# A change to a kernel

A Trainium2 kernel in Tile. Each change is traced through the code before it is run; then its result is given, and at the end why.

## The inputs

From the reference program:

~~~python
D_MODEL = 1024
BATCH = 1
SEQ = 2048
DEPTH = 1
CHUNK = 64
D_MIX = D_MODEL
D_SSM = D_MIX // 2
D_ATT = D_MIX - D_SSM
SSM_GROUP = 16
N_SSM_GROUPS = D_SSM // SSM_GROUP
SSM_STATE = 64
HEAD_DIM = 64
N_HEADS = D_ATT // HEAD_DIM
LEFT_CHUNKS = 8
BAND = (LEFT_CHUNKS + 1) * CHUNK
MAX_REL = 128
D_FF = -(-8 * D_MODEL // (3 * 256)) * 256
D_IN = D_SSM + 3 * D_ATT
EPS = 1e-6
DT_MIN = 1e-3
DT_MAX = 1e-1
kernel_name = "hymba_s5_chunked_attention_block"
_drawn_inputs = setup_inputs
def setup_inputs(seed: int = 0) -> dict:
    key = jax.random.key(seed)
    ks = jax.random.split(key, 24)
    f32 = jnp.float32
    L, G, P, H = DEPTH, N_SSM_GROUPS, SSM_STATE, SSM_GROUP
    def nrm(k, shape, scale):
        return jax.random.normal(k, shape, f32) * scale
    def gain(k, n):
        return 1.0 + 0.05 * jax.random.normal(k, (L, n), f32)
    lam_re = -0.5 + 0.01 * jax.random.normal(ks[3], (L, G, P), f32)
    lam_im = math.pi * jnp.arange(P, dtype=f32)[None, None, :] + 0.01 * jax.random.normal(ks[4], (L, G, P), f32)
    log_dt = jax.random.uniform(ks[5], (L, G), f32, math.log(DT_MIN), math.log(DT_MAX))
    return {
        "x": jax.random.normal(ks[0], (BATCH, SEQ, D_MODEL), f32),
        "norm_mix_g": gain(ks[1], D_MODEL),
        "w_in": nrm(ks[2], (L, D_MODEL, D_IN), D_MODEL ** -0.5),
        "ssm_lam_re": lam_re,
        "ssm_lam_im": lam_im,
        "ssm_log_dt": log_dt,
        "ssm_b_re": nrm(ks[6], (L, G, P, H), (2.0 * H) ** -0.5),
        "ssm_b_im": nrm(ks[7], (L, G, P, H), (2.0 * H) ** -0.5),
        "ssm_c_re": nrm(ks[8], (L, G, H, P), (2.0 * P) ** -0.5),
        "ssm_c_im": nrm(ks[9], (L, G, H, P), (2.0 * P) ** -0.5),
        "ssm_d": nrm(ks[10], (L, G, H), 1.0),
        "ssm_w_glu": nrm(ks[11], (L, D_SSM, D_SSM), D_SSM ** -0.5),
        "ssm_b_glu": nrm(ks[12], (L, D_SSM), 0.02),
        "attn_rel_bias": nrm(ks[13], (L, N_HEADS, 2 * MAX_REL + 1), 0.5),
        "norm_ssm_out_g": gain(ks[14], D_SSM),
        "norm_att_out_g": gain(ks[15], D_ATT),
        "w_out": nrm(ks[16], (L, D_MIX, D_MODEL), D_MIX ** -0.5),
        "norm_ffn_g": gain(ks[17], D_MODEL),
        "w_gate": nrm(ks[18], (L, D_MODEL, D_FF), D_MODEL ** -0.5),
        "w_up": nrm(ks[19], (L, D_MODEL, D_FF), D_MODEL ** -0.5),
        "w_down": nrm(ks[20], (L, D_FF, D_MODEL), D_FF ** -0.5),
        "norm_final_g": 1.0 + 0.05 * jax.random.normal(ks[21], (D_MODEL,), f32),
    }
def setup_inputs(seed=0):
    import zlib
    import numpy as np
    out = dict(_drawn_inputs(seed))
    spreads = {}
    factors = {'ssm_lam_re': 200.0,
     'ssm_b_glu': 8.0,
     'ssm_lam_im': 35.184,
     'ssm_log_dt': 40.232,
     'ssm_b_re': 49.168,
     'ssm_b_im': 49.328,
     'ssm_c_re': 49.432,
     'ssm_c_im': 49.312}
    for name, (base, spread) in spreads.items():
        noise = np.random.default_rng([zlib.crc32(name.encode()), seed]).standard_normal(out[name].shape)
        drawn = base * np.exp(spread * noise) if base else spread * noise
        out[name] = __import__('jax').numpy.asarray(drawn.astype(out[name].dtype))
    for name, factor in factors.items():
        out[name] = (out[name] * factor).astype(out[name].dtype)
    return out
~~~

## The kernel

This version passes the check below.

~~~python
import math
from contextlib import ExitStack
import concourse.bass as bass
import concourse.tile as tile
from concourse import mybir
from concourse.masks import make_identity
F32 = mybir.dt.float32
F32R = mybir.dt.float32r
I32 = mybir.dt.int32
AF = mybir.ActivationFunctionType
ALU = mybir.AluOpType
AX = mybir.AxisListType
P = 128
SEQ, D = 2048, 1024
KT = D // P
DS = 512
NG, CH, NS = 32, 16, 64
NPR = NG // 2
L = 8
NC = SEQ // L
GB, GP = 4, 2
H, HD = 8, 64
SB = 512
NSB = SEQ // SB
FF = 2816
NF = FF // P
HALF = 1024
EPS = 1e-6
LAG = 2
HTS = 9, 5
SW = 15
CUT = -5, -1, 3, 7, 13, 18, 23
ORDER = "tsprf"
PINS = ("tensor",)
YL, YX = 8, 9
X1B = 6
MAGIC = 12582912.0
class Ordered:
    def __init__(self, tc, eng):
        self._tc, self._eng = tc, eng
    def __getattr__(self, name):
        f = getattr(self._eng, name)
        return lambda *a, **b: self._tc.keep_in_program_order(f(*a, **b))
class Engines:
    def __init__(self, tc, names):
        self.sync = tc.nc.sync
        for n in ("tensor", "vector", "scalar", "gpsimd"):
            e = getattr(tc.nc, n)
            setattr(self, n, Ordered(tc, e) if n in names else e)
class K:
    def __init__(self, tc, io):
        self.tc, self.nc, self.io = tc, tc.nc, io
        self.n = 0
        self.te = Ordered(tc, tc.nc.tensor)
    def t(self, pool, tag, shape, dt=F32, **kw):
        self.n += 1
        return pool.tile(list(shape), dt, tag=tag, name=f"{tag}_{self.n}", **kw)
def f32(ap):
    return ap.bitcast(F32)
def newton(k, pool, ps, n, w):
    V = k.nc.vector
    v, f, y, o = (k.t(pool, t, [P, w]) for t in ("nv", "nf", "ny", "no"))
    V.tensor_scalar(v[:], ps, 1.0 / n, EPS, op0=ALU.mult, op1=ALU.add)
    V.tensor_copy(f[:], v[:].bitcast(I32))
    V.tensor_scalar(f[:], f[:], -0.5, 1597463007.0, op0=ALU.mult, op1=ALU.add)
    V.tensor_copy(y[:].bitcast(I32), f[:])
    V.tensor_scalar(v[:], v[:], -0.5, None, op0=ALU.mult)
    for a, b in ((y, o), (o, y), (y, o)):
        V.tensor_tensor(f[:], a[:], a[:], op=ALU.mult)
        V.tensor_tensor(f[:], f[:], v[:], op=ALU.mult)
        V.scalar_tensor_tensor(b[:], f[:], 1.5, a[:], op0=ALU.add, op1=ALU.mult)
    return o
def tok_sums(k, te, ps, c, sq):
    for i in range(4):
        te.matmul(ps[:, c + i : c + i + 1], sq[:, i * P : (i + 1) * P], k.ones[:], start=True, stop=True)
def spread(k, te, pb, o, c):
    for i in range(4):
        te.matmul(pb[:, i * P : (i + 1) * P], o[:, c + i : c + i + 1].to_broadcast([P, P]), k.ident[:], start=True, stop=True)
def rstd_steps(k, te, psum, pool, tag, sq, n, out):
    nt = out.shape[-1] // P
    ps = k.t(psum, *tag)
    for i in range(nt):
        te.matmul(ps[:, i : i + 1], sq[:, i * P : (i + 1) * P], k.ones[:], start=True, stop=True)
    o = newton(k, pool, ps[:, :nt], n, nt)
    yield
    pb = k.t(psum, *tag)
    for i in range(nt):
        te.matmul(pb[:, i * P : (i + 1) * P], o[:, i : i + 1].to_broadcast([P, P]), k.ident[:], start=True, stop=True)
    k.nc.scalar.copy(out, pb[:, : nt * P])
    yield
def mm3(te, out, whi, wlo, xhi, xlo, first, last):
    te.matmul(out, whi, xhi, start=first, stop=False)
    te.matmul(out, whi, xlo, start=False, stop=False)
    te.matmul(out, wlo, xhi, start=False, stop=last)
def split(k, hi, lo, raw, lo_eng=None, nc=None):
    nc = nc or k.nc
    nc.scalar.copy(hi, raw)
    (lo_eng or nc.gpsimd).tensor_tensor(lo, raw, f32(hi), op=ALU.subtract)
def ssm_prologue(k, ident, psum, S):
    tc, nc, io = k.tc, k.nc, k.io
    V = nc.vector
    with tc.tile_pool(name="pro", bufs=1) as p:
        lr, li, ld = (k.t(p, n, [P, NPR]) for n in ("lr", "li", "ld"))
        nc.sync.dma_start(lr[:], io["lam_re"])
        nc.sync.dma_start(li[:], io["lam_im"])
        nc.sync.dma_start(ld[:], io["log_dt"])
        br, bi, cr, ci = (k.t(p, n, [P, NPR, CH]) for n in ("br", "bi", "cr", "ci"))
        nc.sync.dma_start(br[:], io["b_re"])
        nc.sync.dma_start(bi[:], io["b_im"])
        nc.sync.dma_start(cr[:], io["c_re"])
        nc.sync.dma_start(ci[:], io["c_im"])
        ddt = k.t(p, "ddt", [CH, NG])
        nc.sync.dma_start(ddt[:], io["ssm_d"])
        cnt = [0]
        def sm(dt=F32):
            cnt[0] += 1
            return k.t(p, f"s{cnt[0]}", [P, NPR], dt)
        def ts(in0, s1, s2=None, op0=ALU.mult, op1=ALU.add):
            o = sm()
            if s2 is None:
                V.tensor_scalar(o[:], in0[:], s1, None, op0=op0)
            else:
                V.tensor_scalar(o[:], in0[:], s1, s2, op0=op0, op1=op1)
            return o
        def tt(a, b, op):
            o = sm()
            V.tensor_tensor(o[:], a[:], b[:], op=op)
            return o
        def stt(a, s, b, op0, op1):
            o = sm()
            V.scalar_tensor_tensor(o[:], a[:], s, b[:], op0=op0, op1=op1)
            return o
        def rnd(a, s):
            m = ts(a, s, MAGIC, ALU.mult, ALU.add)
            return ts(m, MAGIC, None, ALU.subtract)
        def poly(r, cs):
            o = ts(r, cs[0], cs[1])
            for c in cs[2:]:
                o = tt(o, r, ALU.mult)
                o = ts(o, c, None, ALU.add)
            return o
        def pow2(kk):
            f = ts(kk, 127.0, 8388608.0, ALU.add, ALU.mult)
            i = sm(I32)
            V.tensor_copy(i[:], f[:])
            return i
        def exp_(x):
            x = ts(x, -104.0, 89.0, ALU.max, ALU.min)
            kk = rnd(x, 1.4426950408889634)
            r = stt(kk, -0.693359375, x, ALU.mult, ALU.add)
            r = stt(kk, 2.12194440e-4, r, ALU.mult, ALU.add)
            e = poly(r, [1 / 5040, 1 / 720, 1 / 120, 1 / 24, 1 / 6, 0.5, 1.0, 1.0])
            k1 = ts(kk, -100.0, 100.0, ALU.max, ALU.min)
            k2 = tt(kk, k1, ALU.subtract)
            a, b = pow2(k1), pow2(k2)
            o = sm()
            V.tensor_tensor(o[:], e[:], f32(a[:]), op=ALU.mult)
            o2 = sm()
            V.tensor_tensor(o2[:], o[:], f32(b[:]), op=ALU.mult)
            return o2
        dt = exp_(ld)
        zr, zi = tt(lr, dt, ALU.mult), tt(li, dt, ALU.mult)
        er = exp_(zr)
        kk = rnd(zi, 2.0 / math.pi)
        r = stt(kk, -1.5703125, zi, ALU.mult, ALU.add)
        r = stt(kk, -4.837512969970703125e-4, r, ALU.mult, ALU.add)
        r = stt(kk, -7.54978995489188216e-8, r, ALU.mult, ALU.add)
        r2 = tt(r, r, ALU.mult)
        sp = poly(r2, [2.7557319e-6, -1.9841270e-4, 8.3333333e-3, -1.6666667e-1])
        sp = tt(sp, r2, ALU.mult)
        sn = stt(sp, 1.0, r, ALU.mult, ALU.mult)
        sn = tt(sn, r, ALU.add)
        cp = poly(r2, [-2.7557319e-7, 2.4801587e-5, -1.3888889e-3, 4.1666667e-2])
        cp = tt(cp, r2, ALU.mult)
        cp = tt(cp, r2, ALU.mult)
        cs = stt(r2, -0.5, cp, ALU.mult, ALU.add)
        cs = ts(cs, 1.0, None, ALU.add)
        k4 = rnd(kk, 0.25)
        m = stt(k4, -4.0, kk, ALU.mult, ALU.add)
        m2 = tt(m, m, ALU.mult)
        cm = ts(m2, -1.0, 7.0, ALU.mult, ALU.add)
        cm = tt(cm, m2, ALU.mult)
        cm = ts(cm, -1.0 / 6.0, 1.0, ALU.mult, ALU.add)
        sm_ = ts(m2, -1.0, 4.0, ALU.mult, ALU.add)
        sm_ = tt(sm_, m, ALU.mult)
        sm_ = ts(sm_, 1.0 / 3.0, None, ALU.mult)
        cosv = tt(tt(cs, cm, ALU.mult), tt(sn, sm_, ALU.mult), ALU.subtract)
        sinv = tt(tt(sn, cm, ALU.mult), tt(cs, sm_, ALU.mult), ALU.add)
        ar, ai = tt(er, cosv, ALU.mult), tt(er, sinv, ALU.mult)
        den = tt(tt(lr, lr, ALU.mult), tt(li, li, ALU.mult), ALU.add)
        rden = sm()
        V.reciprocal(rden[:], den[:])
        a1 = ts(ar, 1.0, None, ALU.subtract)
        fr = tt(tt(tt(a1, lr, ALU.mult), tt(ai, li, ALU.mult), ALU.add), rden, ALU.mult)
        fi = tt(tt(tt(ai, lr, ALU.mult), tt(a1, li, ALU.mult), ALU.subtract), rden, ALU.mult)
        def cmul(our, oui, xr, xi, yr, yi, shape, neg=False):
            n = math.prod(shape)
            def v(tag):
                a = k.t(p, tag, [P, 576])[:, :n]
                if len(shape) == 3:
                    return a.rearrange("p (a b c) -> p a b c", a=shape[0], b=shape[1])
                return a.rearrange("p (a b) -> p a b", a=shape[0])
            t1, t2 = v("cm1"), v("cm2")
            V.tensor_tensor(t1, xr, yr, op=ALU.mult)
            V.tensor_tensor(t2, xi, yi, op=ALU.mult)
            V.tensor_tensor(our, t1, t2, op=ALU.subtract)
            t1, t2 = v("cm1"), v("cm2")
            V.tensor_tensor(t1, xr, yi, op=ALU.mult)
            V.tensor_tensor(t2, xi, yr, op=ALU.mult)
            if neg:
                V.scalar_tensor_tensor(oui, t1, -1.0, t2, op0=ALU.mult, op1=ALU.subtract)
            else:
                V.tensor_tensor(oui, t1, t2, op=ALU.add)
        def transposes(b_, wt):
            bst = k.t(p, "bst", [P, 8, 2, NS], bufs=2)
            for q in range(4):
                ps = k.t(psum, "pp", [P, 512])[:].rearrange("p (a b) -> p a b", a=4)
                for c in range(2):
                    k.te.transpose(ps[:, c, :], wt[c][:, q].rearrange("p j c -> p (j c)"), ident[:])
                nc.scalar.copy(bst[:, 2 * q : 2 * q + 2].rearrange("p g c n -> p c g n"), ps[:, :2].rearrange("p c (g n) -> p c g n", g=2))
                if q % 2:
                    yield
            nc.sync.dma_start(S["bst"][b_], bst[:].rearrange("p g c n -> p (g c n)"))
        bbr, bbi = k.t(p, "bbr", [P, NPR, CH]), k.t(p, "bbi", [P, NPR, CH])
        def bc(a, n):
            return a.unsqueeze(2).to_broadcast([P, NPR, n])
        cmul(bbr[:], bbi[:], bc(fr[:], CH), bc(fi[:], CH), br[:], bi[:], [NPR, CH])
        pr, pi = k.t(p, "pr", [P, NPR, 9]), k.t(p, "pi", [P, NPR, 9])
        V.memset(pr[:, :, 0:1], 1.0)
        V.memset(pi[:, :, 0:1], 0.0)
        V.tensor_copy(pr[:, :, 1:2], ar[:].unsqueeze(2))
        V.tensor_copy(pi[:, :, 1:2], ai[:].unsqueeze(2))
        def extend(tr, ti, base, n):
            def b(a):
                return a[:, :, base : base + 1].to_broadcast([P, NPR, n])
            o = 1 if tr.shape[2] == 9 else 0
            cmul(tr[:, :, base + 1 : base + 1 + n], ti[:, :, base + 1 : base + 1 + n],
                 tr[:, :, o : o + n], ti[:, :, o : o + n], b(tr), b(ti), [NPR, n])
        extend(pr, pi, 1, 1)
        extend(pr, pi, 2, 2)
        extend(pr, pi, 4, 4)
        prr, pir = k.t(p, "prr", [P, NPR, L]), k.t(p, "pir", [P, NPR, L])
        for e in range(L):
            V.tensor_copy(prr[:, :, e : e + 1], pr[:, :, L - 1 - e : L - e])
            V.tensor_copy(pir[:, :, e : e + 1], pi[:, :, L - 1 - e : L - e])
        a8 = S["a8"]
        V.tensor_copy(a8[:, 0, :, 0:1], pr[:, :, 8:9])
        V.tensor_copy(a8[:, 1, :, 0:1], pi[:, :, 8:9])
        for b_ in (0, 1, 3):
            extend(a8[:, 0], a8[:, 1], b_, b_ + 1)
        V.tensor_copy(a8[:, :, :, 8:9], a8[:, :, :, 7:8])
        for b_ in (0, 1, 3):
            extend(a8[:, 0, :, 8:], a8[:, 1, :, 8:], b_, b_ + 1)
        for n, e in enumerate((0, 7, 15)):
            V.tensor_scalar(S["sw"][:, n, 0, :], a8[:, 1, :, e], -1.0, None, op0=ALU.mult)
            V.tensor_copy(S["sw"][:, n, 1, :], a8[:, 1, :, e])
        def pc(a, qs, n):
            return a[:, qs, :n].unsqueeze(3).to_broadcast([P, 4, n, CH])
        def cc(a, qs, n):
            return a[:, qs].unsqueeze(2).to_broadcast([P, 4, n, CH])
        for g2 in range(2):
            for c, bt in ((0, bbr), (1, bbi)):
                nc.sync.dma_start(S["bb"][:, g2, c].rearrange("q n m -> n q m"), bt[g2 * NS : (g2 + 1) * NS])
        wts = []
        for b_ in range(4):
            qs = slice(4 * b_, 4 * b_ + 4)
            vt = [k.t(p, f"v{i}", [P, 4, 9, CH], bufs=2) for i in range(2)]
            cmul(vt[0][:], vt[1][:], pc(pr, qs, 9), pc(pi, qs, 9), cc(cr, qs, 9), cc(ci, qs, 9), [4, 9, CH], neg=True)
            for g2 in range(2):
                for c in range(2):
                    nc.sync.dma_start(S["v"][qs, g2, c].rearrange("q n m -> n q m"),
                                      vt[c][g2 * NS : (g2 + 1) * NS].rearrange("n q k c -> n q (k c)"))
            if b_:
                yield
        for b_ in range(4):
            qs = slice(4 * b_, 4 * b_ + 4)
            wt = [k.t(p, f"wt{i}", [P, 4, L, CH], bufs=4) for i in range(2)]
            cmul(wt[0][:], wt[1][:], pc(prr, qs, L), pc(pir, qs, L), cc(bbr, qs, L), cc(bbi, qs, L), [4, L, CH])
            wts.append(wt)
        kt = k.t(p, "kt", [CH, 8, P], bufs=2)
        nc.gpsimd.memset(kt[:], 0.0)
        for b_ in range(4):
            nc.sync.dma_start(S["kt"][:, 8 * b_ : 8 * b_ + 8, 0], kt[:])
        bb = k.t(p, "bbg", [P, NG, CH])
        nc.sync.dma_start(bb[:], S["bb"].rearrange("q g c n m -> (c n) (q g) m"))
        dm = k.t(p, "dm", [CH, NG, CH])
        V.tensor_tensor(dm[:], ident[:CH, :CH].unsqueeze(1).to_broadcast([CH, NG, CH]),
                        ddt[:].unsqueeze(2).to_broadcast([CH, NG, CH]), op=ALU.mult)
        for b_ in range(4):
            gs = slice(8 * b_, 8 * b_ + 8)
            vg = k.t(p, "vg", [P, 8, 9 * CH], bufs=2)
            nc.sync.dma_start(vg[:], S["v"].rearrange("q g c n m -> (c n) (q g) m")[:, gs])
            kt = k.t(p, "kt", [CH, 8, P], bufs=2)
            if b_ == 0:
                yield
            for g0 in (0, 4):
                ps = k.t(psum, "pp", [P, 512])[:].rearrange("p (a b) -> p a b", a=4)
                for g in range(4):
                    k.te.matmul(ps[:CH, g, :], bb[:, 8 * b_ + g0 + g, :], vg[:, g0 + g, : 8 * CH], start=True, stop=True)
                nc.scalar.copy(kt[:, g0 : g0 + 4, :], ps[:CH])
                yield
            V.tensor_tensor(kt[:, :, :CH], kt[:, :, :CH], dm[:, gs], op=ALU.add)
            nc.sync.dma_start(S["kt"][:, gs, 1], kt[:])
        for b_ in range(4):
            yield from transposes(b_, wts[b_])
def u_phase(k, ident, S):
    tc, nc, io = k.tc, k.nc, k.io
    with ExitStack() as cx:
        p1 = cx.enter_context(tc.tile_pool(name="u1", bufs=1))
        p2 = cx.enter_context(tc.tile_pool(name="u2", bufs=2))
        p3 = cx.enter_context(tc.tile_pool(name="u3", bufs=4))
        psum = cx.enter_context(tc.tile_pool(name="ups", bufs=6, space=bass.MemoryType.PSUM))
        psum2 = cx.enter_context(tc.tile_pool(name="ups2", bufs=2, space=bass.MemoryType.PSUM))
        wh, wl = k.t(p1, "wuh", [P, KT, DS], F32R), k.t(p1, "wul", [P, KT, DS], F32R)
        rsn = S["rsn"][:].rearrange("p (c j) -> p j c", j=L)
        te = k.te
        X, ST = {}, {}
        def prep(b, each=None):
            acc = k.t(p2, "acc", [P, 512])
            X[b] = []
            for q in range(KT):
                if b == 0:
                    raw = k.t(p2, "raw", [P, DS])
                    nc.sync.dma_start(raw[:], io["w_in"][q * P : (q + 1) * P, :DS])
                    nc.scalar.activation(wh[:, q, :], raw[:], AF.Copy, scale=k.gm[:, q : q + 1])
                    nc.vector.scalar_tensor_tensor(wl[:, q, :], raw[:], k.gm[:, q : q + 1], f32(wh[:, q, :]),
                                                   op0=ALU.mult, op1=ALU.subtract)
                xt = k.t(p3, "xt", [P, 512])
                nc.sync.dma_start(xt[:], io["xp"][q * P : (q + 1) * P, 2 * b : 2 * b + 2, :].rearrange("p j c -> p (j c)"))
                hi, lo = k.t(p2, f"hi{q}", [P, 512], F32R), k.t(p2, f"lo{q}", [P, 512], F32R)
                nc.scalar.copy(hi[:], xt[:])
                nc.vector.tensor_tensor(lo[:], xt[:], f32(hi[:]), op=ALU.subtract)
                X[b].append((hi, lo))
                sq = acc if q == 0 else k.t(p2, "sq", [P, 512])
                nc.scalar.activation(sq[:], xt[:], AF.Square)
                if q:
                    nc.gpsimd.tensor_tensor(acc[:], acc[:], sq[:], op=ALU.add)
                if each:
                    each(q)
            ST[b] = acc
        def mm(b, f, ps, q):
            fs = slice(f * P, (f + 1) * P)
            mm3(te, ps[:], wh[:, q, fs], wl[:, q, fs], X[b][q][0][:], X[b][q][1][:], q == 0, q == KT - 1)
        def sums(b):
            ps = k.t(psum2, "pp", [P, 512])
            tok_sums(k, te, ps, 0, ST[b])
            with tc.high_priority():
                ST[b] = newton(k, p2, ps[:, :4], D, 4)
        def spread_(b):
            ps = k.t(psum2, "pp", [P, 512])
            spread(k, te, ps, ST[b], 0)
            nc.scalar.copy(rsn[:, 2 * b : 2 * b + 2, :], ps[:].rearrange("p (j c) -> p j c", j=2))
        def evac(b, f, ps):
            us = k.t(p2, "us", [P, 2, NC])
            nc.vector.tensor_tensor(us[:], ps[:].rearrange("p (j c) -> p j c", j=2), rsn[:, 2 * b : 2 * b + 2, :], op=ALU.mult)
            nc.sync.dma_start(S["u"][f * P : (f + 1) * P, 2 * b : 2 * b + 2, :], us[:])
        def group(b, f):
            ps = k.t(psum, "ps", [P, 512])
            for q in range(KT):
                mm(b, f, ps, q)
            return ps
        def finish(b, pss):
            with tc.high_priority():
                spread_(b)
                for f in range(4):
                    evac(b, f, pss[f])
        pss = [k.t(psum, "ps", [P, 512]) for _ in range(4)]
        def first(q):
            for f in range(4):
                mm(0, f, pss[f], q)
        pro = ssm_prologue(k, ident, psum2, S)
        prep(0, first)
        next(pro)
        sums(0)
        held = pss
        for b in range(1, 4):
            prep(b)
            next(pro)
            now = [group(b, 0)]
            finish(b - 1, held)
            now += [group(b, 1), group(b, 2)]
            sums(b)
            held = now + [group(b, 3)]
        next(pro)
        finish(3, held)
        for _ in pro:
            pass
def ssm_unit(k, p, psum, S, b):
    nc = k.an
    F = GB * CH
    U = k.t(p, "U", [P, GB, NC])
    for j in range(L):
        nc.sync.dma_start(U[j * CH : (j + 1) * CH], S["u"][b * F : (b + 1) * F, j, :].rearrange("(g c) t -> c g t", c=CH))
    gs = slice(GB * b, GB * b + GB)
    bst = k.t(p, "Bst", [P, GB, P])
    nc.sync.dma_start(bst[:].rearrange("p g m -> p (g m)"), S["bst"][b // 2][:, (b % 2) * GB * P : (b % 2 + 1) * GB * P])
    tm = k.t(p, "Tm", [P, GB, P])
    for i in range(L):
        nc.sync.dma_start(tm[i * CH : (i + 1) * CH], S["kt"].rearrange("c g a m -> c g (a m)")[:, gs, P - CH * i : 2 * P - CH * i])
    vm = k.t(p, "Vm", [P, GB, P])
    nc.sync.dma_start(vm[:], S["v"].rearrange("q g c n m -> (c n) (q g) m")[:, gs, CH:])
    for _ in range(YL):
        yield
    X = k.t(p, "X", [P, 2, GP, NC])
    for q in range(GP):
        ps = k.t(psum, "pj", [P, 2, NC], bufs=2)
        for g2 in range(2):
            nc.tensor.matmul(ps[:, g2, :], bst[:, 2 * q + g2, :], U[:, 2 * q + g2, :], start=True, stop=True)
        for g2 in range(2):
            for c in range(2):
                nc.scalar.copy(X[g2 * NS : (g2 + 1) * NS, c, q, :], ps[c * NS : (c + 1) * NS, g2, :])
        yield
    a8 = S["a8"]
    qs = slice(GP * b, GP * b + GP)
    Xk = X[:].rearrange("p r q (k s) -> p r q k s", s=8)
    Xe = Xk[:, :, :, :, 7].rearrange("p r q (a b) -> p r q a b", b=8)
    def step(dst, src, e, n):
        ar = a8[:, 0, qs, (0, 7, 15)[e]].unsqueeze(1).to_broadcast([P, 2, GP]).unsqueeze(3).to_broadcast([P, 2, GP, n])
        aw = S["sw"][:, e, :, qs].unsqueeze(3).to_broadcast([P, 2, GP, n])
        t = k.t(p, "st1", [P, 2, GP, NC // 8])
        t2 = k.t(p, "st2", [P, 2, GP, NC // 8])
        nc.vector.tensor_tensor(t[:, :, :, :n], src, ar, op=ALU.mult)
        nc.vector.tensor_tensor(t2[:, :, :, :n], src[:, ::-1], aw, op=ALU.mult)
        nc.vector.tensor_tensor(dst, dst, t[:, :, :, :n], op=ALU.add)
        nc.vector.tensor_tensor(dst, dst, t2[:, :, :, :n], op=ALU.add)
    def carry(dst, end, i0, n):
        for c in range(2):
            for e in range(2):
                t = k.t(p, "fx", [P, GP, NC // 8, 7])[:, :, :n]
                pw = a8[:, c if e == 0 else 1 - c, qs, i0 : i0 + 7].unsqueeze(2).to_broadcast([P, GP, n, 7])
                nc.vector.tensor_tensor(t, end[:, e].unsqueeze(3).to_broadcast([P, GP, n, 7]), pw, op=ALU.mult)
                nc.vector.tensor_tensor(dst[:, c], dst[:, c], t, op=ALU.subtract if e == 1 and c == 0 else ALU.add)
            yield
    for s in range(1, 8):
        step(Xk[:, :, :, :, s], Xk[:, :, :, :, s - 1], 0, NC // 8)
        yield
    for b_ in range(1, 8):
        step(Xe[:, :, :, :, b_], Xe[:, :, :, :, b_ - 1], 1, 4)
        yield
    for a in range(1, 4):
        step(Xe[:, :, :, a : a + 1, 7], Xe[:, :, :, a - 1 : a, 7], 2, 1)
        yield
    yield from carry(Xe[:, :, :, 1:, :7], Xe[:, :, :, :3, 7], 8, 3)
    yield from carry(Xk[:, :, :, 1:, :7], Xk[:, :, :, : NC // 8 - 1, 7], 0, NC // 8 - 1)
    XG = k.t(p, "XG", [P, GB, NC])
    XGv = XG[:].rearrange("p (q g) c -> p q g c", g=2)
    nc.gpsimd.memset(XG[:, :, 0:1], 0.0)
    for g2 in range(2):
        for c in range(2):
            nc.sync.dma_start(XGv[c * NS : (c + 1) * NS, :, g2, 1:], X[g2 * NS : (g2 + 1) * NS, c, :, : NC - 1])
    for _ in range(YX):
        yield
    Y = k.t(p, "X", [P, GB, NC])
    for q in range(GP):
        ps = k.t(psum, "pj", [P, 2, NC], bufs=2)
        for g2 in range(2):
            g = 2 * q + g2
            nc.tensor.matmul(ps[:, g2, :], tm[:, g, :], U[:, g, :], start=True, stop=False)
            nc.tensor.matmul(ps[:, g2, :], vm[:, g, :], XG[:, g, :], start=False, stop=True)
        nc.scalar.copy(Y[:, 2 * q : 2 * q + 2, :], ps[:])
        if q == GP - 1:
            for j in range(L):
                nc.sync.dma_start(S["y"][b * F : (b + 1) * F, j, :].rearrange("(g c) t -> c g t", c=CH), Y[j * CH : (j + 1) * CH])
        yield
SSM_N = YL + GP + 7 + 7 + 3 + 4 + YX + GP
class Unit:
    def __init__(self, gen, n, s0, s1, pre=0):
        self.gen, self.n, self.s0, self.s1, self.pre, self.done = gen, n, s0, s1, pre, 0
    def advance(self, s):
        if s < self.s0 - self.pre:
            return
        want = 1
        if s >= self.s0:
            want += -(-(self.n - 1) * (s - self.s0 + 1) // (self.s1 - self.s0))
        if s >= self.s1 - 1:
            want = self.n + 1
        while self.done < want:
            self.done += 1
            if next(self.gen, self) is self:
                self.done = 1 << 30
def att_phase(k, ident, S):
    tc, nc, io = k.tc, k.an, k.io
    with ExitStack() as cx:
        aw = cx.enter_context(tc.tile_pool(name="aw", bufs=1))
        aa = cx.enter_context(tc.tile_pool(name="aa", bufs=1))
        pv = cx.enter_context(tc.tile_pool(name="av", bufs=8))
        sp = cx.enter_context(tc.tile_pool(name="ssm", bufs=1))
        psum = cx.enter_context(tc.tile_pool(name="aps", bufs=1, space=bass.MemoryType.PSUM))
        psum2 = cx.enter_context(tc.tile_pool(name="aps2", bufs=1, space=bass.MemoryType.PSUM))
        hT, vts, qk = {}, {}, {}
        def load_w(src, f):
            raw = k.t(aw, "raw", [P, 1024], bufs=2)
            nc.sync.dma_start(raw[:].rearrange("p (q f) -> p q f", f=f), src.rearrange("(q p) f -> p q f", p=P))
            wh, wl = k.t(aw, "wh", [P, 1024], F32R, bufs=4), k.t(aw, "wl", [P, 1024], F32R, bufs=4)
            split(k, wh[:], wl[:], raw[:], nc.gpsimd, nc)
            return wh, wl
        def hT_unit(sb):
            hT[sb] = hi, lo = [[k.t(aw, f"{n}{q}", [P, SB], F32R) for q in range(KT)] for n in ("hi", "lo")]
            ts = slice(sb * SB, (sb + 1) * SB)
            xts = []
            def load(q):
                xts.append(k.t(aw, "xt", [P, SB], bufs=3))
                nc.sync.dma_start(xts[q][:], io["xt"][q * P : (q + 1) * P, ts])
            for q in range(2):
                load(q)
            for q in range(KT):
                yield
                if q + 2 < KT:
                    load(q + 2)
                xt = xts[q]
                nc.vector.scalar_tensor_tensor(xt[:], xt[:], k.gm[:, q : q + 1], S["rsn"][:, ts], op0=ALU.mult, op1=ALU.mult)
                nc.scalar.copy(hi[q][:], xt[:])
                nc.gpsimd.tensor_tensor(lo[q][:], xt[:], f32(hi[q][:]), op=ALU.subtract)
            yield
        HT_N = 2 + KT
        def qk_unit(sb, pr):
            ws = [load_w(io["w_in"][:, c0 : c0 + P], P) for c0 in (DS + pr * P, 2 * DS + pr * P)]
            yield
            hi, lo = hT[sb]
            ts = [(k.t(aa, "q2h", [P, SB], F32R, bufs=3), k.t(aa, "q2l", [P, SB], F32R, bufs=3), k.t(aa, "k2", [P, 2 * SB], F32R, bufs=3)) for _ in range(2)]
            qk[sb, pr] = ts
            if sb > 0:
                for hh in range(2):
                    nc.sync.dma_start(f32(ts[hh][2][:, :SB]), S["k"][(sb - 1) % 2, 2 * pr + hh])
            for c in range(2):
                ps = k.t(psum, "pf", [P, 512], bufs=2)
                wh, wl = ws[c]
                for q in range(KT):
                    cs = slice(q * P, (q + 1) * P)
                    mm3(nc.tensor, ps[:], wh[:, cs], wl[:, cs], hi[q][:], lo[q][:], q == 0, q == KT - 1)
                    if q < KT - 1:
                        yield
                for hh in range(2):
                    q2h, q2l, k2 = ts[hh]
                    a = slice(hh * 64, hh * 64 + 64)
                    o = slice(64 - hh * 64, 128 - hh * 64)
                    if c == 0:
                        nc.scalar.activation(q2h[a, :], ps[a, :], AF.Copy, scale=-0.125)
                        nc.vector.scalar_tensor_tensor(q2l[a, :], ps[a, :], -0.125, f32(q2h[a, :]), op0=ALU.mult, op1=ALU.subtract)
                        nc.sync.dma_start(f32(q2h[o, :]), f32(q2h[a, :]))
                        nc.sync.dma_start(f32(q2l[o, :]), f32(q2l[a, :]))
                    else:
                        nc.scalar.copy(k2[a, SB:], ps[a, :])
                        nc.vector.tensor_tensor(k2[o, SB:], ps[a, :], f32(k2[a, SB:]), op=ALU.subtract)
                        if sb < NSB - 1:
                            nc.sync.dma_start(S["k"][sb % 2, 2 * pr + hh], f32(k2[:, SB:]))
                yield
        QK_N = 1 + 2 * KT
        def v_unit(sb, fh):
            for i in range(4):
                vts[4 * sb + i, fh] = k.t(pv, f"v{fh}", [P, H // 2, 2 * HD], F32R)
            c0 = 3 * DS + fh * 256
            ws = [load_w(io["w_in"][r * 512 : (r + 1) * 512, c0 : c0 + 256], 256) for r in range(2)]
            yield
            hi, lo = hT[sb]
            for i in range(4):
                ps = k.t(psum, "pf", [P, 256], bufs=2)
                ic = slice(i * P, (i + 1) * P)
                for q in range(KT):
                    cs = slice((q % 4) * 256, (q % 4 + 1) * 256)
                    wh, wl = (w[:, cs] for w in ws[q // 4])
                    nc.tensor.matmul(ps[:], hi[q][:, ic], wh, start=q == 0, stop=False)
                    nc.tensor.matmul(ps[:], hi[q][:, ic], wl, start=False, stop=False)
                    nc.tensor.matmul(ps[:], lo[q][:, ic], wh, start=False, stop=q == KT - 1)
                    if q % 2 and q < KT - 1:
                        yield
                vt = vts[4 * sb + i, fh]
                pv3 = ps[:].rearrange("p (h d) -> p h d", h=4)
                nc.scalar.copy(vt[:, :, :HD], pv3)
                nc.vector.tensor_tensor(vt[:, :, HD:], pv3, f32(vt[:, :, :HD]), op=ALU.subtract)
                yield
        V_N = 1 + 4 * 4
        class Head:
            pass
        def scores(st):
            sb, pr, hh, qp = st
            h = 2 * pr + hh
            if qp == 0:
                hd = st_head[sb, h] = Head()
                hd.nb = k.t(aa, "nb", [P, 640], bufs=2)
                nc.sync.dma_start(hd.nb[:], bass.AP(S["nb"].tensor, S["nb"].offset + h * 768 + 1, [[1, P], [1, 640]]))
                nc.gpsimd.memset(hd.nb[0:64, 0:64], 1e30)
                nc.gpsimd.memset(hd.nb[64:128, 576:640], 1e30)
                hd.s = {}
                hd.p = None
            hd = st_head[sb, h]
            q2h, q2l, k2 = qk[sb, pr][hh]
            k0 = max(qp, 4) if sb == 0 else qp
            nk = (qp + 5 - k0) * P
            half = nk // 2 if nk > 512 else nk
            nch = nk // half
            ps = k.t(psum2, "sc", [P, 2, 512])
            for c in range(nch):
                cols = slice(k0 * P + c * half, k0 * P + (c + 1) * half)
                for n, q2 in ((0, q2h), (1, q2l)):
                    nc.tensor.matmul(ps[:, c, :half], q2[:, qp * P : (qp + 1) * P], k2[:, cols], start=n == 0, stop=n == 1)
            s = k.t(aa, "s", [P, 640], bufs=4)
            mn, sm, rs = (k.t(aa, n, [P, 1], bufs=4) for n in ("mn", "sm", "rs"))
            nc.vector.tensor_tensor_reduce(
                s[:, :nk].rearrange("p (a b) -> p a b", a=nch), ps[:, :nch, :half],
                hd.nb[:, nk - 1 :: -1].rearrange("p (a b) -> p a b", a=nch), 1.0, 3e38, ALU.add, ALU.min, mn[:])
            nc.scalar.activation(s[:, :nk], s[:, :nk], AF.Exp, bias=mn[:], scale=-1.0, accum_out=sm[:])
            hd.s[qp] = s, k0, nk, sm, rs
        def norm(st):
            s, k0, nk, sm, rs = st_head[st[0], 2 * st[1] + st[2]].s[st[3]]
            nc.vector.reciprocal(rs[:], sm[:])
            nc.gpsimd.tensor_scalar(s[:, :nk], s[:, :nk], rs[:], 1.0, op0=ALU.mult, op1=ALU.mult)
        def transp(st):
            sb, pr, hh, qp = st
            hd = st_head[sb, 2 * pr + hh]
            if qp == 0:
                hd.p = k.t(aa, "pth", [P, 5, 4, P], F32R), k.t(aa, "ptl", [P, 5, 4, P], F32R)
            pth, ptl = hd.p
            s, k0 = hd.s.pop(qp)[:2]
            pt = k.t(psum, "pt", [P, 5, P], bufs=1)
            for kb in range(k0, qp + 5):
                nc.tensor.transpose(pt[:, kb % 5, :], s[:, (kb - k0) * P : (kb - k0 + 1) * P], ident[:])
            runs = [(0, 5)] if sb else ([(4, 5)] if qp == 0 else [(4, 5), (0, qp)])
            for a, b in runs:
                nc.scalar.copy(pth[:, a:b, qp, :], pt[:, a:b, :])
                nc.vector.tensor_tensor(ptl[:, a:b, qp, :], pt[:, a:b, :], f32(pth[:, a:b, qp, :]), op=ALU.subtract)
        def pv_head(st):
            sb, pr, hh, _ = st
            h = 2 * pr + hh
            pth, ptl = st_head[sb, h].p
            if hh == 0:
                yas[sb, pr] = k.t(aa, "ya", [P, SB])
            ya = yas[sb, pr]
            yp = k.t(psum, "pj", [P, 512], bufs=2)
            kbs = [4] + [kb for kb in (range(5, 8) if sb == 0 else (0, 1, 2, 3, 5, 6, 7))]
            for n, kb in enumerate(kbs):
                a, b = max(0, kb - 4), min(3, kb) + 1
                vt = vts[4 * (sb - 1) + kb, h // 4][:, h % 4, :]
                for m, px in ((0, pth), (1, ptl)):
                    nc.tensor.matmul(yp[:, a * P : b * P], vt, px[:, kb % 5, a:b, :].rearrange("p a b -> p (a b)"),
                                     start=n == 0 and m == 0, stop=n == len(kbs) - 1 and m == 1)
            yt = k.t(aa, "yt", [64, SB])
            nc.scalar.copy(yt[:], yp[64:128, :])
            nc.vector.tensor_tensor(ya[hh * 64 : hh * 64 + 64, :], yp[0:64, :], yt[:], op=ALU.add)
            if hh == 1:
                nc.sync.dma_start(S["ya"][sb, pr * P : (pr + 1) * P, :], ya[:])
        def after(s):
            if s >= LAG + 1 and steps[s - LAG - 1][3] == 3:
                pv_head(steps[s - LAG - 1])
            if LAG <= s < len(steps) + LAG:
                transp(steps[s - LAG])
        st_head, yas = {}, {}
        steps = [(sb, pr, hh, qp) for sb in range(NSB) for pr in range(4) for hh in range(2) for qp in range(4)]
        for g in hT_unit(0), qk_unit(0, 0):
            for _ in g:
                pass
        units = []
        for sb in range(NSB):
            g0 = sb * 32
            if sb > 0:
                units += [Unit(hT_unit(sb), HT_N, g0 - HTS[0], g0 - HTS[1], 2), Unit(qk_unit(sb, 0), QK_N, g0 + CUT[0], g0 + CUT[1], 3)]
            units += [Unit(v_unit(sb, 0), V_N, g0 + CUT[1], g0 + CUT[2], 2), Unit(qk_unit(sb, 1), QK_N, g0 + CUT[2], g0 + CUT[3], 2),
                      Unit(qk_unit(sb, 2), QK_N, g0 + CUT[3], g0 + CUT[4], 2), Unit(v_unit(sb, 1), V_N, g0 + CUT[4], g0 + CUT[5], 2),
                      Unit(qk_unit(sb, 3), QK_N, g0 + CUT[5], g0 + CUT[6], 2)]
        for b in range(NG // GB):
            units.append(Unit(ssm_unit(k, sp, psum, S, b), SSM_N, 2 + SW * b, 2 + SW * (b + 1)))
        N = len(steps)
        for s in range(N + LAG + 1):
            for o in ORDER:
                if o == "s" and s < N:
                    scores(steps[s])
                elif o == "r" and s < N:
                    norm(steps[s])
                elif o == "t" and LAG <= s < N + LAG:
                    transp(steps[s - LAG])
                elif o == "p" and s >= LAG + 1 and steps[s - LAG - 1][3] == 3:
                    pv_head(steps[s - LAG - 1])
                elif o == "f" and s < N:
                    for u in units:
                        u.advance(s)
def mix_phase(k, psum, S):
    tc, nc, io = k.tc, k.nc, k.io
    te = k.te
    with ExitStack() as cx:
        my = cx.enter_context(tc.tile_pool(name="my", bufs=1))
        mz = cx.enter_context(tc.tile_pool(name="mz", bufs=1))
        mx = cx.enter_context(tc.tile_pool(name="mx", bufs=1))
        gs, ga, bg = (k.t(mz, n, [P, 4]) for n in ("gs", "ga", "bg"))
        nc.sync.dma_start(gs[:], io["g_ssm"])
        nc.sync.dma_start(ga[:], io["g_att"])
        nc.sync.dma_start(bg[:], io["b_glu"])
        BIG = ("big", [P, 1024])
        W, Wg = {}, {}
        def load_wg():
            for q in range(4):
                wgh, wgl = Wg[q] = k.t(my, f"wgh{q}", [P, DS], F32R), k.t(my, f"wgl{q}", [P, DS], F32R)
                raw = k.t(mz, "sg", [P, DS], bufs=4)
                nc.sync.dma_start(raw[:], io["w_glu"][q * P : (q + 1) * P, :])
                split(k, wgh[:], wgl[:], raw[:], nc.vector)
        def load_wo():
            for n, q in enumerate((4, 5, 6, 7, 0, 1, 2, 3)):
                W[q] = k.t(mx, f"woh{q}", [P, D], F32R), k.t(mx, f"wol{q}", [P, D], F32R)
                raw = k.t(mx, "xt", [P, 1024], bufs=2)
                nc.sync.dma_start(raw[:], io["w_out"][q * P : (q + 1) * P, :])
                split(k, W[q][0][:], W[q][1][:], raw[:], nc.vector if n % 2 else nc.gpsimd)
        def squares(src):
            sq = k.t(mz, "sq", [P, SB], bufs=2)
            for f in range(4):
                if f == 0:
                    nc.scalar.activation(sq[:], src[f], AF.Square)
                else:
                    t = k.t(mz, "sg", [P, SB], bufs=4)
                    nc.scalar.activation(t[:], src[f], AF.Square)
                    nc.gpsimd.tensor_tensor(sq[:], sq[:], t[:], op=ALU.add)
            return sq
        class B:
            pass
        def load(sb):
            b = B()
            b.ya = [k.t(my, f"ya{f}", [P, SB], bufs=2) for f in range(4)]
            b.ys = [k.t(my, f"ys{f}", [P, SB], bufs=2) for f in range(4)]
            b.g = []
            for f in range(4):
                fs = slice(f * P, (f + 1) * P)
                yr = k.t(my, f"yr{f}", [P, L, 64])
                nc.sync.dma_start(yr[:], S["y"][fs, :, sb * 64 : (sb + 1) * 64])
                nc.sync.dma_start(b.ya[f][:], S["ya"][sb, fs])
                nc.scalar.activation(b.ys[f][:].rearrange("p (c j) -> p c j", j=L), yr[:].rearrange("p j c -> p c j"), AF.Gelu_apprx_tanh)
                gh, gl = k.t(my, f"gh{f}", [P, SB], F32R), k.t(my, f"gl{f}", [P, SB], F32R)
                split(k, gh[:], gl[:], b.ys[f][:], nc.vector)
                b.g.append((gh, gl))
            b.sqa = squares([y[:] for y in b.ya])
            return b
        def glu(b):
            for f in range(4):
                ps = k.t(psum, *BIG)
                cs = slice(f * P, (f + 1) * P)
                for q in range(4):
                    mm3(te, ps[:, :512], Wg[q][0][:, cs], Wg[q][1][:, cs], b.g[q][0][:], b.g[q][1][:], q == 0, q == 3)
                sg = k.t(mz, "sg", [P, SB], bufs=4)
                nc.scalar.activation(sg[:], ps[:, :512], AF.Sigmoid, bias=bg[:, f : f + 1])
                nc.vector.tensor_tensor(b.ys[f][:], b.ys[f][:], sg[:], op=ALU.mult)
            b.sqs = squares([y[:] for y in b.ys])
        def rstd1(b):
            ps = k.t(psum, *BIG)
            tok_sums(k, te, ps, 0, b.sqa)
            tok_sums(k, te, ps, 4, b.sqs)
            b.o = newton(k, mz, ps[:, :8], DS, 8)
        def rstd2(b):
            pb = k.t(psum, *BIG)
            for c in range(2):
                spread(k, te, pb[:, c * 512 : (c + 1) * 512], b.o, 4 * c)
            for c, (ys, g) in enumerate(((b.ya, ga), (b.ys, gs))):
                for f in range(4):
                    nc.vector.scalar_tensor_tensor(ys[f][:], ys[f][:], g[:, f : f + 1], pb[:, c * 512 : (c + 1) * 512],
                                                   op0=ALU.mult, op1=ALU.mult)
        def mixed(b):
            b.m = {}
            for n, (q, y) in enumerate(zip((4, 5, 6, 7, 0, 1, 2, 3), b.ya + b.ys)):
                mh, ml = b.m[q] = k.t(mx, f"mh{q}", [P, SB], F32R), k.t(mx, f"ml{q}", [P, SB], F32R)
                split(k, mh[:], ml[:], y[:], nc.gpsimd if n % 2 else nc.vector)
        def w_out(sb, b, i):
            ts = slice(sb * SB, (sb + 1) * SB)
            if i == 0:
                b.sa = k.t(k.mf, "sa", [P, SB])
            rows = slice(i * P, (i + 2) * P)
            xt = k.t(mx, "xt", [P, 1024], bufs=2)
            xv = xt[:].rearrange("p (q t) -> p q t", q=2)
            nc.sync.dma_start(xv, io["xt"][rows, ts].rearrange("(q p) t -> p q t", p=P))
            ps = k.t(psum, *BIG)
            for c in range(2):
                fc = slice((i + c) * P, (i + c + 1) * P)
                for n, q in enumerate((4, 5, 6, 7, 0, 1, 2, 3)):
                    mm3(te, ps[:, c * 512 : (c + 1) * 512], W[q][0][:, fc], W[q][1][:, fc], b.m[q][0][:], b.m[q][1][:], n == 0, n == 7)
            nc.vector.tensor_tensor(xt[:], xt[:], ps[:], op=ALU.add)
            nc.sync.dma_start(S["x1"][rows, ts].rearrange("(q p) t -> p q t", p=P), xv)
            if i == 0:
                nc.scalar.activation(b.sa[:], xt[:, :512], AF.Square)
                nc.scalar.activation(xt[:, 512:], xt[:, 512:], AF.Square)
            else:
                nc.scalar.activation(xt[:], xt[:], AF.Square)
                nc.gpsimd.tensor_tensor(b.sa[:], b.sa[:], xt[:, :512], op=ALU.add)
            nc.gpsimd.tensor_tensor(b.sa[:], b.sa[:], xt[:, 512:], op=ALU.add)
        load_wg()
        b = load(0)
        glu(b)
        load_wo()
        rstd1(b)
        nxt = load(1)
        glu(nxt)
        rstd2(b)
        xr = None
        for sb in range(NSB):
            mixed(b)
            for n in range(4):
                if n == 0 and 0 < sb < NSB - 1:
                    nxt = load(sb + 1)
                    glu(nxt)
                w_out(sb, b, 2 * n)
                if n in (0, 1) and xr:
                    next(xr)
                if n in (1, 2) and sb + 1 < NSB:
                    (rstd1, rstd2)[n - 1](nxt)
            xr = rstd_steps(k, te, psum, k.mf, BIG, b.sa[:], D, S["rsn"][:, sb * SB : (sb + 1) * SB])
            b = nxt
    return xr
def ffn_phase(k, psum, S, xr):
    tc, nc, io = k.tc, k.nc, k.io
    with ExitStack() as cx:
        fa = cx.enter_context(tc.tile_pool(name="fa", bufs=1))
        fb = cx.enter_context(tc.tile_pool(name="fb", bufs=1))
        rsn = S["rsn"]
        BIG = ("big", [P, 1024])
        def build(hf):
            hT = {}
            for c in range(2):
                ts = slice(hf * HALF + c * 512, hf * HALF + (c + 1) * 512)
                for q in range(KT):
                    hi, lo = k.t(fa, f"hi{q}_{c}", [P, 512], F32R), k.t(fa, f"lo{q}_{c}", [P, 512], F32R)
                    xt = k.t(fa, "x1", [P, 512], bufs=X1B)
                    nc.sync.dma_start(xt[:], S["x1"][q * P : (q + 1) * P, ts])
                    nc.vector.scalar_tensor_tensor(xt[:], xt[:], k.gf[:, q : q + 1], rsn[:, ts], op0=ALU.mult, op1=ALU.mult)
                    split(k, hi[:], lo[:], xt[:], nc.gpsimd if q % 2 else nc.vector)
                    hT[q, c] = hi, lo
            return hT
        def gate_up(f, hT):
            pss = []
            for w_ in (io["w_gate"], io["w_up"]):
                raw = k.t(fa, "raw", [P, 1024], bufs=2)
                nc.sync.dma_start(raw[:].rearrange("p (q f) -> p q f", f=P),
                                  w_[:, f * P : (f + 1) * P].rearrange("(q p) f -> p q f", p=P))
                wh, wl = k.t(fb, "wh", [P, 1024], F32R, bufs=2), k.t(fb, "wl", [P, 1024], F32R, bufs=2)
                split(k, wh[:], wl[:], raw[:])
                ps = k.t(psum, *BIG)
                for c in range(2):
                    for q in range(KT):
                        cs = slice(q * P, (q + 1) * P)
                        hi, lo = hT[q, c]
                        mm3(k.te, ps[:, c * 512 : (c + 1) * 512], wh[:, cs], wl[:, cs], hi[:], lo[:], q == 0, q == KT - 1)
                pss.append(ps)
            sg = k.t(fb, "sg", [P, HALF], bufs=2)
            nc.scalar.activation(sg[:], pss[0][:], AF.Silu)
            nc.vector.tensor_tensor(sg[:], sg[:], pss[1][:], op=ALU.mult)
            hh, hl = k.t(fb, "hh", [P, HALF], F32R, bufs=3), k.t(fb, "hl", [P, HALF], F32R, bufs=3)
            split(k, hh[:], hl[:], sg[:], nc.vector)
            return hh, hl
        def load_d(f):
            raw = k.t(fb, "rawd", [P, 1024], bufs=2)
            nc.sync.dma_start(raw[:], io["w_down"][f * P : (f + 1) * P, :])
            dh, dl = k.t(fb, "dh", [P, 1024], F32R, bufs=2), k.t(fb, "dl", [P, 1024], F32R, bufs=2)
            split(k, dh[:], dl[:], raw[:])
            return dh, dl
        def down(hs, ds, tiles, acc, t0=0, tn=HALF):
            pss = [k.t(psum, *BIG) for _ in tiles]
            for n, ((hh, hl), (dh, dl)) in enumerate(zip(hs, ds)):
                for i, ps in zip(tiles, pss):
                    ic = slice(i * P, (i + 1) * P)
                    for c in range(t0, t0 + tn, 512):
                        e = min(512, tn)
                        tc_ = slice(c, c + e)
                        o = ps[:, c % 1024 : c % 1024 + e]
                        mm3(k.te, o, dh[:, ic], dl[:, ic], hh[:, tc_], hl[:, tc_], n == 0, n == len(hs) - 1)
            ts = slice(t0, t0 + tn)
            for i, ps in zip(tiles, pss):
                nc.vector.tensor_tensor(acc[i][:, ts], acc[i][:, ts], ps[:, ts], op=ALU.add)
        def finish(hf, acc, t0, tn):
            ts = slice(t0, t0 + tn)
            sa, rs = k.t(fb, "sa", [P, 512], bufs=2), k.t(fb, "rs", [P, 512])
            for i in range(KT):
                if i == 0:
                    nc.scalar.activation(sa[:, :tn], acc[i][:, ts], AF.Square)
                else:
                    t = k.t(fb, "sg", [P, HALF], bufs=2)
                    nc.scalar.activation(t[:, :tn], acc[i][:, ts], AF.Square)
                    nc.vector.tensor_tensor(sa[:, :tn], sa[:, :tn], t[:, :tn], op=ALU.add)
            yield
            r = rstd_steps(k, k.te, psum, fb, BIG, sa, D, rs[:, :tn])
            next(r)
            yield
            next(r)
            for i in range(KT):
                nc.vector.scalar_tensor_tensor(acc[i][:, ts], acc[i][:, ts], k.go[:, i : i + 1], rs[:, :tn], op0=ALU.mult, op1=ALU.mult)
                nc.sync.dma_start(io["out"][i * P : (i + 1) * P, hf * HALF + t0 : hf * HALF + t0 + tn], acc[i][:, ts])
            yield
        hT = build(0)
        fin = [xr]
        for hf in range(2):
            hs, ds, acc = [], [], []
            for f in range(NF):
                hs.append(gate_up(f, hT))
                if f < 2:
                    for g in fin:
                        next(g)
                if f == 1:
                    for i in range(KT):
                        a = k.t(fb, f"acc{i}", [P, HALF])
                        nc.sync.dma_start(a[:], S["x1"][i * P : (i + 1) * P, hf * HALF : (hf + 1) * HALF])
                        acc.append(a)
                if f >= 2 and f % 2 == 0:
                    for i in range(KT):
                        down(hs[f - 2 : f], ds[f - 2 : f], [i], acc)
                ds.append(load_d(f))
            if hf == 0:
                hT = build(1)
                for i in (0, 4):
                    down(hs[-2:], ds[-2:], range(i, i + 4), acc)
                fin = [finish(hf, acc, t, 512) for t in (0, 512)]
                for g in fin:
                    next(g)
            else:
                done = None
                for t0 in (0, 512):
                    for i in (0, 4):
                        down(hs[-2:], ds[-2:], range(i, i + 4), acc, t0, 512)
                        if done:
                            next(done)
                    done = finish(hf, acc, t0, 512)
                    next(done)
                for _ in done:
                    pass
def block_kernel(tc, io, phases="pusamf"):
    nc = tc.nc
    k = K(tc, io)
    k.an = Engines(tc, PINS)
    with ExitStack() as cx:
        dram = cx.enter_context(tc.tile_pool(name="dram", bufs=1, space=bass.MemoryType.DRAM))
        cp = cx.enter_context(tc.tile_pool(name="const", bufs=1))
        def pp():
            return tc.tile_pool(name="psum", bufs=4, space=bass.MemoryType.PSUM)
        S = {
            "u": k.t(dram, "u", [DS, L, NC]), "y": k.t(dram, "y", [DS, L, NC]),
            "ya": k.t(dram, "ya_s", [NSB, DS, SB]), "x1": k.t(dram, "x1", [D, SEQ]),
            "k": k.t(dram, "ks", [2, H, P, SB]), "nb": k.t(dram, "nbs", [H, 768]),
            "bst": k.t(dram, "bsts", [4, P, 8 * P]), "v": k.t(dram, "vs", [NPR, 2, 2, NS, 9 * CH]),
            "bb": k.t(dram, "bbs", [NPR, 2, 2, NS, CH]), "kt": k.t(dram, "kts", [CH, NG, 2, P]),
        }
        k.names = {n: a.tensor.name for n, a in S.items()}
        S["a8"] = k.t(cp, "a8", [P, 2, NPR, 16])
        S["sw"] = k.t(cp, "sw", [P, 3, 2, NPR])
        ident = k.t(cp, "ident", [P, P])
        make_identity(nc, ident)
        k.ident = ident
        k.ones = k.t(cp, "ones", [P, 1])
        nc.vector.memset(k.ones[:], 1.0)
        k.gm, k.gf, k.go = (k.t(cp, n, [P, KT]) for n in ("g_mix", "g_ffn", "g_final"))
        for n, g in (("g_mix", k.gm), ("g_ffn", k.gf), ("g_final", k.go)):
            nc.sync.dma_start(g[:], io[n])
        S["rsn"] = k.t(cp, "rsn", [P, SEQ])
        with tc.tile_pool(name="nbp", bufs=1) as p:
            nbt = k.t(p, "nbt", [H, 768])
            nc.sync.dma_start(nbt[:], io["rel_bias"])
            nc.vector.tensor_scalar(nbt[:], nbt[:], -1.0, None, op0=ALU.mult)
            nc.sync.dma_start(S["nb"][:], nbt[:])
        u_phase(k, ident, S)
        att_phase(k, ident, S)
        with pp() as psum, tc.tile_pool(name="mf", bufs=1) as mf:
            k.mf = mf
            xr = mix_phase(k, psum, S)
            ffn_phase(k, psum, S, xr)
    return k
def layout(inputs):
    import numpy as np
    a = {n: np.ascontiguousarray(v) for n, v in inputs.items()}
    def pairs(v):
        return np.ascontiguousarray(v.reshape(NPR, 2, NS, -1).transpose(1, 2, 0, 3).reshape(P, NPR, -1))
    def cols(v):
        return np.ascontiguousarray(v.reshape(-1, P).T)
    r = {
        "xt": a["x"][0].T, "xp": a["x"][0].reshape(NC, L, D).transpose(2, 1, 0), "w_in": a["w_in"][0], "w_glu": a["ssm_w_glu"][0], "w_out": a["w_out"][0],
        "w_gate": a["w_gate"][0], "w_up": a["w_up"][0], "w_down": a["w_down"][0],
        "g_mix": cols(a["norm_mix_g"][0]), "g_ffn": cols(a["norm_ffn_g"][0]), "g_final": cols(a["norm_final_g"]),
        "g_ssm": cols(a["norm_ssm_out_g"][0]), "g_att": cols(a["norm_att_out_g"][0]), "b_glu": cols(a["ssm_b_glu"][0]),
        "lam_re": pairs(a["ssm_lam_re"][0])[:, :, 0], "lam_im": pairs(a["ssm_lam_im"][0])[:, :, 0],
        "log_dt": pairs(np.repeat(a["ssm_log_dt"][0][:, None], NS, 1))[:, :, 0],
        "b_re": pairs(a["ssm_b_re"][0]), "b_im": pairs(a["ssm_b_im"][0]),
        "c_re": pairs(a["ssm_c_re"][0].transpose(0, 2, 1)), "c_im": pairs(a["ssm_c_im"][0].transpose(0, 2, 1)),
        "ssm_d": a["ssm_d"][0].T,
        "rel_bias": np.pad(a["attn_rel_bias"][0][:, ::-1], ((0, 0), (0, 511)), mode="edge"),
    }
    return {n: np.ascontiguousarray(v) for n, v in r.items()}
def kernel(**inputs):
    import numpy as np
    import concourse.bacc as bacc
    from concourse.bass_utils import run_bass_kernel_spmd
    nc = bacc.Bacc("TRN2", target_bir_lowering=False, num_devices=1)
    arrays, io = {}, {}
    for name, a in layout(inputs).items():
        arrays[f"in_{name}"] = a
        io[name] = nc.dram_tensor(f"in_{name}", a.shape, mybir.dt.from_np(a.dtype), kind="ExternalInput").ap()
    io["out"] = nc.dram_tensor("out", (D, SEQ), F32, kind="ExternalOutput").ap()
    with tile.TileContext(nc) as tc:
        block_kernel(tc, io)
    r = run_bass_kernel_spmd(nc, [arrays], core_ids=[0])
    return np.ascontiguousarray(r.results[0]["out"].T)[None]
~~~

## The check

Each version is built for the chip and then run in the instruction-level simulator with its race detector on. The run must end, and the outputs must be finite and agree with the reference within bounds. A version can fail by a data race, a semaphore race, a deadlock, NaN or inf, wrong values, a read of memory that it has not written, or a refusal by the build. The simulator fills memory that was never written with NaN and refuses most reads of bytes that still belong to an earlier tile. Tile gives a tile its slot at its first write; tiles of one tag take their slots in the order in which the code first writes them, while other ready work may be reordered; a deadlock over slots is found when the kernel is built.

## Change 1, to the kernel above

~~~diff
--- before.py
+++ after.py
@@ -31,7 +31,7 @@
 SW = 15
 CUT = -5, -1, 3, 7, 13, 18, 23
 ORDER = "tsprf"
-PINS = ("tensor",)
+PINS = ("tensor", "vector", "scalar", "gpsimd")
 YL, YX = 8, 9
 X1B = 6
 MAGIC = 12582912.0
~~~

### Trace

1. Diff, one hunk: `PINS = ("tensor",)` becomes `("tensor", "vector", "scalar", "gpsimd")`. `Engines` now wraps those three engines too in `Ordered`, so every call through `k.an` goes through `keep_in_program_order`. `k.an` is used in `ssm_unit` and `att_phase`. No shape, tag, bank or index changes; `sync` stays unwrapped.

2. Operands and data values: each instruction is the one issued before, with its dependencies, so no read is moved ahead of its write. What is new is a chain along each of Vector, Scalar and GpSimd in code order. The question is therefore whether code order always agrees with slot release: a first write stuck for a slot now holds everything behind it on its engine.

3. `pth`, `ptl`, bufs=1. ORDER "tsprf" puts `transp` before `pv_head`. At s=6, `transp(steps[4])` has qp=0 and its `nc.scalar.copy(pth[...])` first-writes a new `pth`, while `pv_head(steps[3])` in the same trip still reads the old one. Is that a cycle? PE order is transposes, scores(6) matmuls, pv matmuls. Scores(6) needs `sc` freed by the Vector reduce of s=5, which lies ahead of the stuck copy. The pv matmuls need the old `pth`, the V tiles and a `pj` slot, all served earlier. PE gets there and the copy is freed. Closed.

4. `hi{q}`/`lo{q}`, bufs=1. The next block's unit runs from g0+23 with pre=2; its first advance only loads `xt`. `qk_unit(sb,3)` ends at g0+22 (`s >= self.s1 - 1`). Old readers come first in code. `wh`/`wl` with bufs=4 take two per unit, and a unit's load at pre steps overlaps only the preceding unit. Closed.

5. `q2h`, `q2l`, `k2`, bufs=3, two tiles of each per `qk_unit`. Number them: pr 0 gives 0, 1; pr 1 gives 2, 3; pr 2 gives 4, 5. Scores read tile 0 at s=0..3, tile 1 at 4..7, tile 2 at 8..11, tile 3 at 12..15.

6. `qk_unit(0,1)`: CUT 3..7, n=17. Want is 5 at s=3 and 9 at s=4. Advance 1 loads, advances 2..9 are c=0, so evacuation of c=0 falls at s=4. Tile 3 needs tile 0, last read at s=3. Passes.

7. `qk_unit(0,2)`: CUT 7..13. Want at s=7 is 1+ceil(16/6)=4, at s=8 is 7, at s=9 is 9. So at s=9, phase "f", the c=0 evacuation runs: `nc.scalar.activation(q2h[a, :], ...)` for hh=0 (tile 4) and hh=1 (tile 5). Tiles 2, 3, 4 hold the three slots then, and tile 5 must wait for tile 2, whose last reader is the scores matmul at s=11.

8. Can PE reach scores(11) with that write stuck? `sc` has bufs=1. Scores(10) can write it, since the reduce of s=9 precedes phase "f" of s=9. Scores(11) then needs `sc` released by `nc.vector.tensor_tensor_reduce` of s=10. On Vector, code order puts the s=9 `scalar_tensor_tensor(q2l[a, :], ...)` of hh=1 before that reduce. It reads `q2h` of tile 5, which the stuck activation has yet to write, and itself needs the third `q2l` slot, held by tile 2 as well.

9. The ring: Vector `q2l` of tile 5 (s=9) waits for tile 2; tile 2 waits for the PE scores(11); those wait for `sc`; `sc` waits for the Vector reduce of s=10; that waits in program order for the `q2l` write. Pinning only PE lets that reduce go around the stuck instruction, so before the change the ring is open.

10. Is there slack elsewhere? `pf` bufs=2 only affects PE; a second `sc` does not exist; no fourth `q2h`/`q2l` slot exists. All are fixed counts, independent of timing. The `k2` DMA of tile 5 (s=7) waits too, but on `sync`.

11. Forecast: the cycle at s=9..11 in the first block is certain under any schedule honouring the pins, and the build's slot search should report it before anything runs. No race or value fault can be met earlier.

Verdict before the run: it deadlocks (chance of passing: 4 in 100).

### Result

The version deadlocked.

~~~text
DeadlockException: Deadlock detected!
Tile U_743_2780 (needed by I-2781, InstDMACopy from kernel.py::393) is waiting for a slot of tag 'U' of pool 'ssm' (bufs=1); all of that tag's slots are held by U_540_1968.
Tile Tm_745_2791 (needed by I-2792, InstDMACopy from kernel.py::399) is waiting for a slot of tag 'Tm' of pool 'ssm' (bufs=1); all of that tag's slots are held by Tm_542_1979.
Tile Vm_746_2800 (needed by I-2801, InstDMACopy from kernel.py::401) is waiting for a slot of tag 'Vm' of pool 'ssm' (bufs=1); all of that tag's slots are held by Vm_543_1988.
Tile xt_839_3099 (needed by I-3100, InstDMACopy from kernel.py::503) is waiting for a slot of tag 'xt' of pool 'aw' (bufs=3); all of that tag's slots are held by xt_807_2991, xt_808_2993, xt_838_3094.
Tile Bst_967_3605 (needed by I-3606, InstDMACopy from kernel.py::396) is waiting for a slot of tag 'Bst' of pool 'ssm' (bufs=1); all of that tag's slots are held by Bst_744_2789.
Tile raw_728_2707 (needed by I-2708, InstDMACopy from kernel.py::493) is waiting for a slot of tag 'raw' of pool 'aw' (bufs=2); all of that tag's slots are held by raw_670_2445, raw_673_2451.
Tile nb_721_2671 (needed by I-2672, InstDMACopy from kernel.py::581) is waiting for a slot of tag 'nb' of pool 'aa' (bufs=2); all of that tag's slots are held by nb_621_2268, nb_683_2483.
Tile q2h_610_2229 (needed by I-2340, InstActivation from kernel.py::43) is waiting for a slot of tag 'q2h' of pool 'aa' (bufs=3); all of that tag's slots are held by q2h_550_2008, q2h_553_2011, q2h_607_2226.
Tile pt_660_2414 (needed by I-2415, InstMatmult from kernel.py::43) is waiting for a slot of tag 'pt' of pool 'aps' (bufs=1); all of that tag's slots are held by pt_645_2358.
If the tiles on a line above must be live at the same time, raise bufs= for their tag or give some of them another tag.
  line 986, in kernel: with tile.TileContext(nc) as tc:
~~~

## Trying a fix

Steps 7 to 9 found it: `q2h_610` is tile 5 and its holders `q2h_550`, `q2h_553`, `q2h_607` are tiles 2, 3, 4. With `q2h` and `q2l` at `bufs=4`, tile 5 takes tile 1's slots. SBUF lacks 4096 bytes per partition, so tag `s` gives up one slot.

~~~diff
--- before.py
+++ after.py
@@ -518,5 +518,5 @@
             yield
             hi, lo = hT[sb]
-            ts = [(k.t(aa, "q2h", [P, SB], F32R, bufs=3), k.t(aa, "q2l", [P, SB], F32R, bufs=3), k.t(aa, "k2", [P, 2 * SB], F32R, bufs=3)) for _ in range(2)]
+            ts = [(k.t(aa, "q2h", [P, SB], F32R, bufs=4), k.t(aa, "q2l", [P, SB], F32R, bufs=4), k.t(aa, "k2", [P, 2 * SB], F32R, bufs=3)) for _ in range(2)]
             qk[sb, pr] = ts
             if sb > 0:
@@ -595,5 +595,5 @@
                 for n, q2 in ((0, q2h), (1, q2l)):
                     nc.tensor.matmul(ps[:, c, :half], q2[:, qp * P : (qp + 1) * P], k2[:, cols], start=n == 0, stop=n == 1)
-            s = k.t(aa, "s", [P, 640], bufs=4)
+            s = k.t(aa, "s", [P, 640], bufs=3)
             mn, sm, rs = (k.t(aa, n, [P, 1], bufs=4) for n in ("mn", "sm", "rs"))
             nc.vector.tensor_tensor_reduce(
~~~

Tile 1 is last read at s=7, before the s=9 evacuation. `k2` may keep three: its pinned copies for tile 5 come at s=12, after scores(11). `transp` precedes `scores` in a trip, so two `s` tiles are live and three suffice. The attention phase grows from 210048 to 211584 bytes per partition, below the 212224 counted for the feed-forward phase, which fits. The `pth` inversion of step 3 stays closed. A miscount of space or a hidden ring remains. Chance of passing: 86 in 100.

The patched version passed the check.

The run confirms that two more slots and one fewer `s` tile fit and pass; the patched version was not run on a chip. It cures the fault with all four pins kept, and gives up one `s` slot of possible overlap. "SBUF lacks 4096 bytes per partition" gives the added bytes, not the shortfall: with `s` at four the attention phase would count 210048 + 4096 = 214144 bytes, which is 1152 above the roughly 208 KiB (212992 bytes) that the Trainium skill's page "SBUF — State Buffer" gives as usable. That rests on a count: no run kept `s` at four. The k2 count of three passed. Later `CUT` bounds for `qk_unit(0,2)` are another, untried place.

## Why change 1 failed

Under pins, a first write that waits for a slot holds every later instruction of its engine, so the slot's last reader must need nothing issued behind that write. Here it does: `ORDER` puts `transp` before `scores`, and under pinned PE the s=11 transposes need the s=10 `pt` copies, which stand behind the stuck write. Before the change Scalar and Vector were unpinned, so those copies and the `sc` reduce could go ahead of it.

On a chip. The build stops while the instructions are being ordered, so no program exists and nothing reaches a chip.

The trace in hindsight. Steps 7 to 9 decided it, and the message confirms the held tiles.

Step 9 routes the ring through "those wait for `sc`". That link holds by the code, but PE stops earlier, at the s=11 transpose waiting for `pt`; the message prints a `pt` wait and none for `sc`.

Step 10 contains a false statement: "The `k2` DMA of tile 5 (s=7) waits too". That DMA stands under `if sb > 0`, and sb is 0, so none exists; the message has no `k2` line.

The patched version keeps the pins and the inversion of step 3, and builds and passes, so the closures of steps 3 and 4 hold in it.

To carry over. When an engine is newly held to code order, take each first write that must wait for a slot, and check whether the slot's last reader needs anything that engine issues after it, following every other slot wait in the reader engine's own order; single-slot tags such as `pt` and `sc` are the first to look at.
